# A change to a kernel

A Trainium2 kernel in raw Bass. Each change is traced through the code before it is run; then its result is given, and at the end why.

## The inputs

From the reference program:

~~~python
D_MODEL = 2048
BATCH = 1
SEQ = 256
DEPTH = 2
CHUNK = 64
N_META = 16
Q_BLOCK = 128
N_MIXERS = 2
RMS_EPS = 1e-6
DA_HEADS = 8
DA_HEAD_DIM = D_MODEL // (2 * DA_HEADS)
DA_V_DIM = 2 * DA_HEAD_DIM
ROPE_THETA = 500000.0
ROPE_DIM = DA_HEAD_DIM // 4
POOL_WINDOWS = (2, 4, 8, 16)
POOL_GROUPS = len(POOL_WINDOWS)
POOL_GROUP_DIM = D_MODEL // POOL_GROUPS
N_ATTN_LAYERS = (DEPTH + 1) // 2
N_POOL_LAYERS = DEPTH // 2
DEPTH_2 = 1
PLE_DIM = 256
NORM_EPS = 1e-6
RW_HEADS = 16
RW_HEAD_DIM = 64
RW_WIDTH = RW_HEADS * RW_HEAD_DIM
RW_DECAY_LORA = 64
RW_A_LORA = 64
RW_GATE_LORA = 160
RW_GN_EPS = 64e-5
RW_COLS = 3 * RW_WIDTH + RW_DECAY_LORA + RW_A_LORA + RW_GATE_LORA
RW_SPLITS = (RW_WIDTH, 2 * RW_WIDTH, 3 * RW_WIDTH, 3 * RW_WIDTH + RW_DECAY_LORA, 3 * RW_WIDTH + RW_DECAY_LORA + RW_A_LORA)
MLA_HEADS = 8
MLA_Q_RANK = 512
MLA_KV_RANK = 512
MLA_NOPE = 128
MLA_ROPE = 64
MLA_V = 128
MLA_COLS = MLA_Q_RANK + MLA_KV_RANK + MLA_ROPE
ROPE_BASE = 10000.0
D_FF = 5632
def setup_inputs(seed=0):
    out = dict(first_inputs(seed))
    for name, value in second_inputs(seed + 1).items():
        if name != "x":
            out[name + "_2"] = value
    return out
def setup_inputs(seed=0):
    import zlib
    import numpy as np
    out = dict(_drawn_inputs(seed))
    spreads = {}
    factors = {'pre_mix_norm_2': 2.904,
     'rw_w2_2': 8.0,
     'rw_k_k_2': 7.636,
     'rw_lnx_w_2': 35.959,
     'rw_lnx_b_2': 36.711,
     'mla_q_norm_2': 8.0,
     'mla_kv_norm_2': 8.0,
     'post_mix_norm_2': 5.35,
     'pre_ffn_norm_2': 4.68,
     'conv_b_2': 4.758,
     'post_ffn_norm_2': 22.845,
     'ple_norm_2': 30.396}
    for name, (base, spread) in spreads.items():
        noise = np.random.default_rng([zlib.crc32(name.encode()), seed]).standard_normal(out[name].shape)
        drawn = base * np.exp(spread * noise) if base else spread * noise
        out[name] = __import__('jax').numpy.asarray(drawn.astype(out[name].dtype))
    for name, factor in factors.items():
        out[name] = (out[name] * factor).astype(out[name].dtype)
    return out
~~~

## The kernel

This version passes the check below. Parts that the changes do not touch are left out, as marked.

~~~python
from contextlib import ExitStack
import math
import numpy as np
import concourse.bass as bass
from concourse import mybir
F32 = mybir.dt.float32
F32R = mybir.dt.float32r
I32 = mybir.dt.int32
ALU = mybir.AluOpType
ACT = mybir.ActivationFunctionType
AX = mybir.AxisListType
P = 128
D = 2048
META = 16
SEQ = 256
# ... lines 16 to 18 left out
SLOT_N = 512
# ... lines 20 to 27 left out
RW_N = 64
# ... lines 29 to 32 left out
MLA_SCALE = 192 ** -0.5
# ... lines 34 to 46 left out
    ("lnx_w", 8), ("lnx_b", 8), ("q_norm", 4), ("kv_norm", 4), ("post_mix", 16), ("pre_ffn", 16),
    ("conv_w", 3 * 88), ("conv_b", 88), ("post_ffn", 16), ("inv_freq", 1), ("rope_sign", 1),
]
PARAM, N_PARAMS = {}, 0
for _name, _count in PARAMS_OF:
    PARAM[_name] = N_PARAMS
    N_PARAMS += _count
# ... lines 54 to 60 stand in the diff
        at[name] = (n, n + count)
        n += count
    return at, n
def stage_consts():
    def fill(table, parts):
        at, n = columns(table)
        out = np.zeros((P, n), np.float32)
        for name, (a, b) in at.items():
            out[:, a:b] = parts[name]
        return out
    p = np.arange(P)
    head = (p[:, None] // 64 == p[None, :] // 64).astype(np.float32)
    base = fill(CONSTS_OF, {"ident": np.eye(P), "ones": np.ones((P, P)), "head_ones": head})
    inv = np.float32(500000.0) ** (-np.arange(0, 32, 2, dtype=np.float32) / np.float32(32))
    ang = (np.arange(ROWS, dtype=np.float32)[:, None] * inv[None, :]).astype(np.float32)
    ang = ang[:, p % 16].T
    sign = np.where(p % 32 < 16, -1.0, 1.0)[:, None]
    first = fill(CONSTS_FIRST, {"rope_cos": np.cos(ang), "rope_sin": np.sin(ang) * sign})
    i, t = (p % 64)[:, None], np.arange(64)[None, :]
    parts = {"before": i < t, "upto": i <= t, "after": i > t, "eye": i == t}
# ... lines 81 to 87 stand in the diff
def at(value, i, step):
    return value if i is None else i * step + value
class Steps:
    def __init__(self, engine, sem):
        self.engine, self.sem, self.n, self.turn, self.per = engine, sem, 0, None, 0
    def did(self, instruction):
        instruction.then_inc(self.sem, 1)
        self.n += 1
        self.settle()
# ... lines 97 to 99 left out
        self.turn, self.per, self.start = turn, per, self.n
    def leave(self, turns):
        assert self.n - self.start == self.per, f"a turn has {self.n - self.start} steps"
        self.n = self.start + self.per * turns
        self.turn = None
class Chip:
    def __init__(self, nc, ctx):
# ... lines 107 to 115 left out
        self.consts = self.sb(ctx, "consts", [P, columns(CONSTS_OF)[1]])
        self.small = self.sb(ctx, "small", [P, 64])
        self.ps = ctx.enter_context(nc.psum_tensor("banks", [P, 8, 512], F32))
# ... lines 119 to 121 left out
    def sem(self, name):
        if name not in self.names:
            self.names[name] = self.ctx.enter_context(self.nc.semaphore(name))
        return self.names[name]
    def const(self, name):
        a, b = columns(CONSTS_OF)[0][name]
        return self.consts[:, a:b]
    def param(self, name, k, rows=P):
        return self.params[0:rows, PARAM[name] + k:PARAM[name] + k + 1]
def wide(table, n):
    return table.unsqueeze(1).to_broadcast([P, n, table.shape[1]])
# ... lines 133 to 147 left out
def products(c, pe, n, x, tiles, outs, cols, first, last, i=None, step=0, ready=None, each=False, before=None, halves=(0, 1), used=True, single=None):
# ... lines 149 to 224 left out
def sum_squares(c, pe, acc, bank, cols, ready, value, done):
    pe.wait_ge(ready, value)
    n = cols.stop - cols.start
    for j in range(4):
        m = pe.matmul(c.ps[:, bank, 0:n], c.const("ones"), acc[:, j, cols], start=j == 0, stop=j == 3)
    m.then_inc(done, 1)
def root(c, act, bank, out, cols, ready, value, done, width=D, eps="eps", at=0):
    act.wait_ge(ready, value)
    act.activation(out[:, cols], c.ps[:, bank, at:at + cols.stop - cols.start], ACT.Sqrt,
                   bias=c.eps[eps], scale=1.0 / width).then_inc(done, 1)
# ... lines 235 to 254 left out
def begin_act(c, act, cols, g_pre):
# ... lines 256 to 263 left out
    act.copy(c.small[:, 4:5], c.eps["eps"])
# ... lines 265 to 282 left out
def boundary_dve(c, dve, st, t, b, norm, cols, g_pre, between, gained=None):
    dve.wait_ge(c.sem("root_done"), norm + 1)
    st.did(dve.reciprocal(t["rs"][:, cols], t["sd"][:, cols]))
# ... lines 286 to 367 left out
def h_sums_pe(c, pe, cols, squares):
    pe.wait_ge(c.sem("squares_ready"), squares)
    for bank, a, part in spare(cols):
        m = pe.matmul(c.ps[:, bank, a:a + part.stop - part.start], c.const("ones"), c.y[:, 0, part], start=True, stop=True)
    m.then_inc(c.sem("stats_done"), 1)
def pre_root_act(c, act, t, norm, cols):
    act.wait_ge(c.sem("stats_done"), norm + 1)
    for bank, a, part in spare(cols):
        m = act.activation(t["sd"][:, part], c.ps[:, bank, a:a + part.stop - part.start], ACT.Sqrt, bias=c.eps["eps"], scale=1.0 / D)
    m.then_inc(c.sem("root_done"), 1)
def pre_root_dve(c, dve, st, t, norm, cols):
    dve.wait_ge(c.sem("root_done"), norm + 1)
    st.did(dve.reciprocal(t["rs"][:, cols], t["sd"][:, cols]))
# ... lines 381 to 394 left out
def y_sums_begin_pe(c, pe, t, base, cols, bank, a):
    pe.wait_ge(c.sem("y_added"), Y_ADDED * (base // 4) + (3 if base == 12 else 4))
    for j in range(2 if base == 12 else 1):
        pe.matmul(c.ps[:, bank, a:a + cols.stop - cols.start], c.const("ones"), t["acc"][:, j, cols], start=j == 0, stop=False)
def y_sums_end_pe(c, pe, t, base, cols, bank, a):
    for j in range(4):
        pe.wait_ge(c.sem("y_squared"), Y_SQUARED * (base // 4) + 3 + j + 1)
        m = pe.matmul(c.ps[:, bank, a:a + cols.stop - cols.start], c.const("ones"), t["sq"][:, j, cols], start=False, stop=j == 3)
# ... lines 403 to 420 left out
def gained(c, act, chunk, j, cols, g_post, src):
    k = 4 * chunk + j
    return act.activation(c.y[:, k, cols], src, ACT.Copy, scale=c.param(g_post, k))
def sqrt_table(c, act):
    act.activation(c.small[:, 5:6], c.small[:, 4:5], ACT.Sqrt)
def y_take_act(c, act, chunk, done, cols, base, t, g_post):
    n, half = cols.stop - cols.start, 4 * (chunk % 2)
    bank = lambda j: c.ps[:, half + j, 0:n]
    if chunk == 2:
        act.wait_ge(c.sem("y_added"), Y_ADDED * (base // 4) + 1)
    if chunk < 3:
        act.wait_ge(c.sem("slot_used"), done)
        act.activation((t["sq"] if chunk else t["acc"])[:, :, cols], c.ps[:, half:half + 4, 0:n], ACT.Square).then_inc(c.sem("y_squared"), 1)
# ... lines 434 to 439 left out
    for j in range(4):
# ... lines 441 to 444 left out
        act.activation(t["sq"][:, j, cols], bank(j), ACT.Square).then_inc(c.sem("y_squared"), 1)
# ... lines 446 to 450 left out
def y_add_dve(c, dve, chunk, cols, base, t):
# ... lines 452 to 455 left out
    dve.tensor_tensor(t["acc"][:, :, cols], t["acc"][:, :, cols], t["sq"][:, :, cols], ALU.add).then_inc(c.sem("y_added"), 1)
# ... lines 457 to 477 left out
SCALE = 128 ** -0.5
# ... lines 479 to 493 left out
    sp.dma_start(t["first"][:], a["consts_first"]).then_inc(c.sem("consts_in"), 16)
    slot(3)
def attn_pe(c, t, pe):
    ps, S = c.ps, c.sem
# ... lines 498 to 515 left out
    def begin_sums():
        pe.wait_ge(S("consts_in"), 32)
        pe.wait_ge(S("squares_ready"), 1)
        for j in range(2):
            m = pe.matmul(ps[:, 7, 0:ROWS], c.const("ones"), c.y[:, j, :], start=j == 0, stop=j == 1)
        m.then_inc(S("stats_done"), 1)
        pe.wait_ge(S("lam_steps"), 1)
        pe.matmul(ps[:, 4, 0:2], c.const("ones"), t["lam"][:, 0:2], start=True, stop=True).then_inc(S("lam_steps"), 1)
    def head(h, i, proj, cur, old):
# ... lines 525 to 564 left out
        if old:
# ... lines 566 to 569 left out
            for j in range(tiles):
                m = pe.matmul(ps[:, 5 if cur else 7, 0:ROWS], c.const("ones"), t["osq"][:, j, :], start=j == 0, stop=j == tiles - 1)
# ... lines 572 to 579 left out
        if cur:
# ... lines 581 to 583 left out
            idt = c.const("ident")
# ... lines 585 to 604 left out
def attn_act(c, t, act):
    ps, S = c.ps, c.sem
    begin_act(c, act, slice(0, ROWS), "pre0")
    def head(h, i, proj, cur, old):
# ... lines 609 to 616 left out
        if h == 0:
            root(c, act, 7, t["sd"], slice(0, ROWS), S("stats_done"), 1, S("root_done"))
# ... lines 619 to 622 left out
        if cur:
# ... lines 624 to 629 left out
            for comp in range(2):
                if comp and proj:
                    sp(6)
                for q, a, b, keys in BLOCKS:
                    s = SCORES_AT[q]
                    m = act.activation(t["p"][a:b, comp, q, 0:keys], ps[a:b, 4 + comp, s:s + keys], ACT.Exp,
                                       bias=t["st"][a:b, 6 + 3 * comp + q:7 + 3 * comp + q], scale=SCALE,
# ... lines 637 to 649 left out
        if old:
            w("osum_done", h - 1)
            act.activation(t["so"][:], ps[:, 5 if cur else 7, 0:ROWS], ACT.Sqrt, bias=c.eps["eps"],
# ... lines 653 to 676 left out
    S = c.sem
# ... lines 678 to 683 left out
def attn_dve(c, t, dve, st):
    ps, S = c.ps, c.sem
# ... lines 686 to 693 left out
    first, _ = columns(CONSTS_FIRST)
    cos = t["first"][0:32, first["rope_cos"][0]:first["rope_cos"][1]]
    sin = t["first"][0:32, first["rope_sin"][0]:first["rope_sin"][1]]
    wide32 = lambda x, n: x.unsqueeze(1).to_broadcast([32, n, ROWS])
# ... lines 698 to 706 left out
    def head(h, i, proj, cur, old):
# ... lines 708 to 710 left out
        if proj:
# ... lines 712 to 715 left out
            if h == 0:
                dve.wait_ge(S("root_done"), 1)
                st.did(dve.reciprocal(t["rs"][:], t["sd"][:]))
# ... lines 719 to 734 left out
                m = dve.tensor_reduce(t["st"][a:b, q:q + 4:3], ps[a:b, 4:6, s:s + keys], AX.X, ALU.max)
            st.did(m)
            dve.tensor_scalar(t["st"][:, 6:12], t["st"][:, 0:6], -SCALE, None, ALU.mult).then_inc(S("negmax_ready"), 1)
# ... lines 738 to 748 left out
        if cur:
# ... lines 750 to 754 left out
            st.did(dve.reciprocal(t["st"][:, 18:24], t["st"][:, 12:18]))
            st.did(dve.tensor_scalar(t["st"][:, 21:24], t["st"][:, 21:24], t["lam"][:, 4:5], None, ALU.mult))
# ... lines 757 to 783 left out
        if old:
            w("oroot_done", h - 1)
            st.did(dve.reciprocal(t["ro"][:], t["so"][:]))
# ... lines 787 to 810 left out
    S = c.sem
# ... lines 812 to 840 left out
POOL_FROM = [ROWS - SEQ - width for width in POOL_WINDOWS]
def mid_act(c, t, act):
    S = c.sem
# ... lines 844 to 846 left out
    root(c, act, 0, t["sd"], R, S("stats_done"), 2, S("root_done"))
# ... lines 848 to 874 left out
    root(c, act, 0, t["sd"], BOTH, S("stats_done"), 4, S("root_done"))
    split_hi(c, act, n0 + 18)
    boundary_act(c, act, 2, BOTH, "pre_mix", {1: lambda: split_hi(c, act, FIRST_SLOT["rw_down"] + 3)})
def mid_pool(c, t, pool, st, a):
    S = c.sem
    R = slice(0, ROWS)
    for g, width in enumerate(POOL_WINDOWS):
# ... lines 882 to 885 left out
        src, flip, f = u, 0, POOL_FROM[g]
        for n in range(g + 1):
            s, dst = 2 ** n, t["sums"][flip]
            pool.tensor_copy(dst[:, :, f:f + s], src[:, :, f:f + s])
            st.did(pool.tensor_tensor(dst[:, :, f + s:], src[:, :, f + s:], src[:, :, f:ROWS - s], ALU.add))
            src, flip = dst, 1 - flip
        if g:
            pool.wait_ge(S("mixed_ready"), g)
        st.did(pool.tensor_scalar(t["mixed"][:, :, BOTH], src[:, :, BOTH], 1.0 / width, None, ALU.mult))
# ... lines 895 to 897 left out
    S, ps = c.sem, c.ps
# ... lines 899 to 948 left out
CHUNKS = SEQ // RW_N
# ... lines 950 to 952 left out
def angles_begin_dve(c, t, dve, st):
    parts = (6.28125, 2029 * 2.0 ** -20, 2 * math.pi - 6.28125 - 2029 * 2.0 ** -20)
# ... lines 955 to 960 left out
    for part in parts:
        st.did(dve.scalar_tensor_tensor(out=x[:], in0=turns[:], scalar=-part, in1=x[:], op0=ALU.mult, op1=ALU.add))
# ... lines 963 to 967 left out
    st.did(dve.scalar_tensor_tensor(out=x[:], in0=x[:], scalar=math.pi / 2, in1=t["turn"][:], op0=ALU.add, op1=ALU.subtract))
    dve.tensor_scalar(x[:], x[:], pi, -pi, ALU.min, ALU.max).then_inc(c.sem("angles_ready"), 1)
def shifted(c, dve, st, t, half, tiles, mu, mu_at, out, taken, split=None, behind=None):
# ... lines 971 to 980 left out
        lo_part(c, dve, behind, 0)
    for j in range(tiles):
        m = dve.scalar_tensor_tensor(out=out[:, j, :], in0=out[:, j, :], scalar=c.param(mu, mu_at + j),
                                     in1=z[:, j, 1:257], op0=ALU.mult, op1=ALU.add)
    m.then_inc(c.sem(taken + "_out"), 1)
    dve.wait_ge(c.sem(taken + "_out"), turn)
# ... lines 987 to 1002 stand in the diff
    ps, S = c.ps, c.sem
    first_two_pe(c, pe, FIRST_SLOT["rw_down"], c.xa, 2, BOTH, 3, [(banks(c, 0, SEQ)[:3], BOTH), (banks(c, 1, SEQ), BOTH)])
    t4 = lambda s: [(k, 4 * s + k) for k in range(4)]
    ones = c.const("head_ones")
    at_, cuts = [slice(0, 64), slice(64, 128)], [slice(64 * x, 64 * x + 64) for x in range(CHUNKS)]
    def head_sums(src, bank, done):
        for j in range(4):
            m = pe.matmul(ps[:, bank + j // 2, 256 * (j % 2):256 * (j % 2) + 256], ones, src[:, j, :], start=True, stop=True)
        m.then_inc(S(done), 1)
    for b in range(2):
# ... lines 1013 to 1015 left out
        for s in range(4 if b else 0):
            products(c, pe, n + s, c.xa, t4(s), banks(c, 1, SEQ), BOTH, s == 0, s == 3)
            if s == 0:
                pe.wait_ge(S("centred_squared"), 1)
                norm_sums(c, pe, t, t["sq"], "vars_done")
            if s == 2:
                norm_back(c, pe, t, t["sq"], 2)
        def small(slot, parts):
# ... lines 1024 to 1026 left out
            for j in range(4):
                a = slice(j * P, j * P + P)
                for w, y, z in ((w_hi, x_hi, 0), (w_hi, x_lo, 1), (w_lo, x_hi, 2)):
                    for bank, k, x, rows, first, last in parts:
                        out = ps[:, bank + j // 2, 256 * (j % 2):256 * (j % 2) + 256]
                        m = pe.matmul(out, w[rows, k, a], y[rows, x, :], start=first and z == 0, stop=last and z == 2)
# ... lines 1033 to 1037 left out
        for s in range(4):
            if s == 1:
# ... lines 1040 to 1043 left out
                norm_sums(c, pe, t, t["bon"], "kk_summed")
# ... lines 1045 to 1047 left out
            if s == 3:
                norm_back(c, pe, t, t["bon"], 2 * b + 1)
        small(n + 9, [(0, 1, 1, slice(0, P), True, False), (0, 2, 2, slice(0, P), False, True)])
        pe.wait_ge(S("rw_taken"), 3 * b + 2)
        for s in range(4):
            products(c, pe, n + 10 + s, c.xa, t4(s), banks(c, 1, SEQ), BOTH, s == 0, s == 3)
            if s == 2:
                pe.wait_ge(S("bonus_in"), b + 1)
                head_sums(t["bon"], 2, "bonus_summed")
# ... lines 1057 to 1059 left out
        def grams(src, base):
            for j in range(4):
                for x in range(CHUNKS):
                    for p in range(2):
                        u = unit(j, x // 2, p)
                        m = pe.matmul(ps[at_[x % 2], base + u // 4, 128 * (u % 4):128 * (u % 4) + 128],
                                      src[at_[p], j, cuts[x]], t["ar"][at_[p], j, x, :], start=True, stop=True)
# ... lines 1067 to 1083 left out
        for level in range(1, 6):
            v = 2 * (5 * b + level - 1)
            pe.wait_ge(S("masked_ready"), 5 * b + level)
            if level == 1:
                pe.wait_ge(S("grams_taken"), 3 * b + 2)
            for g in range(2):
                if level > 1:
# ... lines 1091 to 1097 left out
            if level == 1:
                pe.wait_ge(S("grams_taken"), 3 * b + 3)
            for g in range(2):
                pe.wait_ge(S("t_ready"), v + g + 1)
                for u in range(8 * g, 8 * g + 8):
                    for q in range(2):
                        cut = slice(64 * (u % 8), 64 * (u % 8) + 64)
                        if level < 5:
# ... lines 1106 to 1110 left out
        for src, base in ((t["bt"], 0), (t["kt"], 2), (t["v"], 4)):
            for j in range(4):
                for cc in range(2):
                    out = ps[:, base + j // 2, 128 * (2 * (j % 2) + cc):128 * (2 * (j % 2) + cc) + 128]
                    part = src[:, j, 128 * cc:128 * cc + 128]
                    if base == 4:
                        m = pe.matmul(out, part, mask_of(t, "centre"), start=True, stop=True)
                    else:
                        m = pe.transpose(out, part, c.const("ident"))
# ... lines 1120 to 1130 left out
        for x in range(CHUNKS):
            q, cc, v = x % 2, x // 2, CHUNKS * b + x
            own = [(p, j, unit(j, cc, p), 4 * p + j, slice(64 * j, 64 * j + 64)) for j in range(4) for p in range(2)]
            if x:
                pe.wait_ge(S("state_ready"), 3 * b + x)
                for p, j, u, u8, cut in own:
                    m = pe.matmul(ps[at_[q], 4 + p, cut], t["ar"][at_[p], j, x, 0:64], t["state"][at_[p], j, :], start=True, stop=True)
# ... lines 1138 to 1141 left out
                for p, j, u, u8, cut in own:
                    m = pe.matmul(ps[at_[p], 2, cut], t["state"][at_[p], j, :], t["ar"][at_[p], j, x, 64:128], start=True, stop=True)
# ... lines 1144 to 1146 left out
            for p, j, u, u8, cut in own:
                rhs = t["pb"][at_[q], u8, :] if x else t["la"][at_[q], u, :]
# ... lines 1149 to 1152 left out
            if x < CHUNKS - 1:
                for pair in range(0, 8, 2):
                    for p, j, u, u8, cut in own[pair:pair + 2]:
                        pe.matmul(ps[at_[p], 1, cut], t["nb"][at_[q], u, :], t["sa"][at_[q], u8, :], start=True, stop=False)
# ... lines 1157 to 1159 left out
            for pair in range(0, 8, 2):
                for p, j, u, u8, cut in own[pair:pair + 2]:
                    pe.matmul(ps[at_[p], 3, cut], t["sa"][at_[q], u8, :], t["mr"][at_[q], u, :], start=True, stop=False)
# ... lines 1163 to 1165 left out
def rw_act(c, t, act):
    ps, S = c.ps, c.sem
# ... lines 1168 to 1171 left out
    first = FIRST_SLOT["rw_half0"]
# ... lines 1173 to 1182 left out
    for b in range(2):
# ... lines 1184 to 1190 left out
        for bank, out, name in ((0, t["w"], "w0"), (2, t["a"], "a0")):
            for j in range(4):
                m = act.activation(out[:, j, :], ps[:, bank + j // 2, 256 * (j % 2):256 * (j % 2) + 256], ACT.Sigmoid,
                                   bias=c.param(name, 4 * b + j))
        m.then_inc(S("wa_taken"), 1)
        act.wait_ge(S("rw_taken_out"), 3 * b + 1)
        if b:
            act.wait_ge(S("rw_out"), 1)
        for j in range(4):
            act.activation(t["bon"][:, j, :], t["k"][:, j, :], ACT.Square, scale=c.param("k_k", 4 * b + j))
        for j in range(4):
            m = act.activation(t["kk"][:, j, :], t["k"][:, j, :], ACT.Copy, scale=c.param("k_k", 4 * b + j))
# ... lines 1203 to 1209 stand in the diff
        act.activation(t["w"][:], t["w"][:], ACT.Exp, scale=-DECAY)
        act.activation(t["cs"][:], t["tt4"], ACT.Exp, scale=-DECAY).then_inc(S("act_step"), 1)
        act.wait_ge(S("act_step"), b + 2)
        act.activation(t["tt4"], t["tt4"], ACT.Exp, scale=DECAY).then_inc(S("exps_ready"), 1)
        split_hi(c, act, n + 10)
        split_hi(c, act, n + 11)
        act.wait_ge(S("slot_used"), n + 10)
# ... lines 1217 to 1220 left out
        act.copy(t["bon"][:], half(2)).then_inc(S("bonus_taken"), 1)
        split_hi(c, act, n + 15)
        split_hi(c, act, n + 16)
        for level in range(1, 6):
            for g in range(2):
                v = 2 * (5 * b + level - 1) + g + 1
                act.wait_ge(S("tm_done"), v)
                act.copy(t["tt"][:, 8 * g:8 * g + 8, :], ps[:, g, :].rearrange("p (u i) -> p u i", u=8)).then_inc(S("t_ready"), 1)
            if level == 1:
                split_hi(c, act, n + 17)
            if level == 3:
                split_hi(c, act, n + 18)
            if level == 5:
# ... lines 1234 to 1241 left out
        for x in range(CHUNKS):
            q, v = slice(64 * (x % 2), 64 * (x % 2) + 64), CHUNKS * b + x + 1
            act.wait_ge(S("sa_done"), v)
            act.copy(t["sa"][q], ps[q, 0, :].rearrange("p (u i) -> p u i", u=8)).then_inc(S("sa_taken"), 1)
            act.wait_ge(S("yt_done"), v)
            act.copy(t["yt"][:, :, 64 * x:64 * x + 64], ps[:, 3, 0:256].rearrange("p (j i) -> p j i", j=4)).then_inc(S("yt_copied"), 1)
            if x == 2:
                split_hi(c, act, n + 21)
        act.wait_ge(S("yt_added"), 3 * (b + 1))
# ... lines 1251 to 1257 stand in the diff
    pool.wait_ge(S("stats_done"), 5)
    pool.wait_ge(S("x_ready"), x_before(3))
    pool.dma_start(t["masks"][:], a["consts_rw"]).then_inc(S("consts_rw_in"), 16)
    masks, _ = columns(CONSTS_RW)
    k_a = PARAM["k_a"]
    st.did(pool.tensor_scalar(c.small[:, 8:16], c.params[:, k_a:k_a + 8], -1.0, 1.0, ALU.mult, ALU.add))
    for b in range(2):
# ... lines 1265 to 1279 left out
        for level in range(1, 6):
            if level > 1:
                pool.wait_ge(S("tm_done"), 2 * (5 * b + level - 1))
            mask = t["masks"][:, masks[f"level{level}"][0]:masks[f"level{level}"][1]]
            pool.tensor_tensor(t["lm"][:], t["ll"][:], wide(mask, 16), ALU.mult).then_inc(S("masked_ready"), 1)
def rw_dve(c, t, dve, st):
    ps, S = c.ps, c.sem
    n = FIRST_SLOT["rw_down"]
    masks, _ = columns(CONSTS_RW)
    mask = lambda name, k=16: wide(t["masks"][:, masks[name][0]:masks[name][1]], k)
# ... lines 1290 to 1295 left out
    st.did(dve.reciprocal(t["rs"][:, BOTH], t["sd"][:, BOTH]))
# ... lines 1297 to 1312 left out
    for b in range(2):
# ... lines 1314 to 1322 left out
        src, dst, other = t["w"][:], t["cs"][:], t["tt4"]
        for level in range(6):
            s, a, d = 2 ** level, by_chunk(src), by_chunk(dst)
            dve.tensor_copy(d[:, :, 0:s], a[:, :, 0:s])
            st.did(dve.tensor_tensor(d[:, :, s:], a[:, :, s:], a[:, :, 0:RW_N - s], ALU.add))
            src, dst, other = dst, other, dst
            if level in (0, 2):
# ... lines 1330 to 1337 stand in the diff
        dve.wait_ge(S("key_scaled"), b + 1)
        shifted(c, dve, st, t, 1, 4, "mu_rkv", 4 * b, t["r"], "rw_taken", n + 10, n + 11)
        lo_part(c, dve, n + 11, 1)
        dve.wait_ge(S("norm_spread"), 2 * b + 1)
        st.did(dve.tensor_tensor(t["kk"][:], t["kk"][:], half(2), ALU.mult))
        for j in range(4):
            m = dve.scalar_tensor_tensor(out=t["bon"][:, j, :], in0=t["r"][:, j, :], scalar=c.param("r_k", 4 * b + j),
# ... lines 1345 to 1354 left out
        dve.tensor_copy(t["ends"][:], t["cs"][:].rearrange("p j (x i) -> p j x i", x=CHUNKS)[:, :, :, RW_N - 1])
# ... lines 1356 to 1379 left out
        for level in range(1, 6):
            for g in range(2):
                v = 2 * (5 * b + level - 1) + g + 1
                dve.wait_ge(S("xy_done"), v)
                us = slice(8 * g, 8 * g + 8)
                if level < 5:
# ... lines 1386 to 1389 left out
            if level == 1:
                split_lo(c, dve, n + 16)
            elif level < 4:
                lo_part(c, dve, n + 17, level - 2)
            else:
                lo_part(c, dve, n + 18, level - 4)
            if level == 2:
                kept_take(c, dve, t, 6 * b + 1)
            if level == 4:
                kept_take(c, dve, t, 6 * b + 2)
        split_lo(c, dve, n + 19)
        st.did(dve.tensor_tensor(t["bon"][:], t["bon"][:], t["v"][:], ALU.mult))
# ... lines 1402 to 1407 left out
        for x in range(CHUNKS):
            q, v = slice(64 * (x % 2), 64 * (x % 2) + 64), CHUNKS * b + x + 1
            if x:
                dve.wait_ge(S("p_done"), 3 * b + x)
                dve.tensor_tensor(t["pb"][q].rearrange("p (q j) i -> p q j i", q=2), lv[q, :, :, x // 2, :],
# ... lines 1413 to 1415 left out
            if x < CHUNKS - 1:
                end = t["ends"][:, :, x:x + 1].to_broadcast([P, 4, RW_N])
                grown = ps[:, 1, 0:256].rearrange("p (j i) -> p j i", j=4)
                dve.wait_ge(S("ds_done"), 3 * b + x + 1)
                if x:
                    st.did(dve.tensor_tensor(t["state"][:], t["state"][:], grown, ALU.add))
                    grown = t["state"][:]
                dve.tensor_tensor(t["state"][:], grown, end, ALU.mult).then_inc(S("state_ready"), 1)
# ... lines 1424 to 1429 left out
            if x:
                y_added(x)
            if x == 1:
                lo_part(c, dve, n + 20, 1)
            if x == 2:
                lo_part(c, dve, n + 21, 0)
            if x == 3:
# ... lines 1437 to 1443 stand in the diff
    st.did(dve.tensor_tensor(t["yt"][:], t["yt"][:], c.ps[:, 2:4, :].rearrange("p b (j r) -> p (b j) r", j=2), ALU.mult))
    for j in range(4):
        m = dve.tensor_scalar(t["yt"][:, j, :], t["yt"][:, j, :], c.param("lnx_w", 4 * b + j),
                              c.param("lnx_b", 4 * b + j), ALU.mult, ALU.add)
    m.then_inc(c.sem("rw_normed"), 1)
def rw_gated(c, t, pool, st, b):
    pool.wait_ge(c.sem("rw_normed"), b + 1)
    st.did(pool.tensor_tensor(t["yt"][:], t["yt"][:], t["bon"][:], ALU.add))
# ... lines 1452 to 1455 left out
def mla_pe(c, t, rw, pe):
    ps, S = c.ps, c.sem
    n = FIRST_SLOT["mla_in"]
    low_bank = lambda x: ps[:, 4 - 4 * x, SEQ:2 * SEQ]
    def low_sums(x):
        pe.wait_ge(S("low_squared"), x + 2)
        tiles = 4 if x else 1
        for j in range(tiles):
            m = pe.matmul(low_bank(x), c.const("ones"), t["sq4"][:, j, :], start=j == 0, stop=j == tiles - 1)
        m.then_inc(S("low_summed"), 1)
    for x in range(2):
# ... lines 1467 to 1470 left out
        for s in range(4):
# ... lines 1472 to 1474 left out
            if s == x == 0:
                pe.wait_ge(S("centred_squared"), 2)
                norm_sums(c, pe, rw, rw["sq"], "vars_done")
            if (x, s) == (0, 2):
                norm_back(c, pe, rw, rw["sq"], 4)
# ... lines 1480 to 1492 left out
    def v_turned(x):
        pe.wait_ge(S("up_taken"), x + 1)
        for j in range(4):
            for kb in range(2):
                m = pe.transpose(ps[:, V_BANK[x] + kb, P * j:P * j + P], t["vt4"][:, j, P * kb:P * kb + P], c.const("ident"))
        m.then_inc(S("v_turned"), 1)
    def scores(h):
        e, bank = h % 2, h % 2
        rows = slice(64 * e, 64 * e + 64)
        for b in range(2):
            out = ps[:, bank, SEQ * b:SEQ * b + P * (b + 1)]
            pe.matmul(out, t["qn"][:, h, P * b:P * b + P], t["kn"][:, h, 0:P * (b + 1)], start=True, stop=False)
            m = pe.matmul(out, t["qp"][rows, h // 2, P * b:P * b + P], t["kpe"][rows, 0:P * (b + 1)], start=False, stop=True)
        m.then_inc(S("mla_scores"), 1)
    def turned(h):
        bank = 2 + h % 2
        pe.wait_ge(S("mla_probs"), h + 1)
        pe.transpose(ps[:, bank, 0:P], t["pm"][:, h % 2, 0, 0:P], c.const("ident"))
        pe.transpose(ps[:, bank, P:2 * P], t["pm"][:, h % 2, 1, 0:P], c.const("ident"))
        pe.transpose(ps[:, bank, 2 * P:3 * P], t["pm"][:, h % 2, 1, P:2 * P], c.const("ident")).then_inc(S("mla_turned"), 1)
# ... lines 1513 to 1536 left out
def mla_act(c, t, rw, act):
    ps, S = c.ps, c.sem
    n = FIRST_SLOT["mla_in"]
    def low_root(x):
        act.wait_ge(S("low_summed"), x + 1)
        act.activation(t["low_rs"][:, x, :], ps[:, 4 - 4 * x, SEQ:2 * SEQ], ACT.Sqrt, bias=c.eps["eps"], scale=1.0 / 512).then_inc(S("low_rooted"), 1)
    for m in range(2, 10):
        split_hi(c, act, n + m)
        if m == 2:
            rw_root(c, rw, act, 1)
# ... lines 1547 to 1581 left out
    def exps(h):
# ... lines 1583 to 1585 left out
        for i, (b, a, z, keys) in enumerate(MLA_BLOCKS):
            m = act.activation(t["pm"][a:z, h % 2, b, 0:keys], ps[a:z, h % 2, SEQ * b:SEQ * b + keys], ACT.Exp,
                               bias=t["ms"][a:z, h % 2, 2 + b:3 + b], scale=MLA_SCALE, accum_out=t["ms"][a:z, h % 2, 4 + b:5 + b])
# ... lines 1589 to 1606 left out
def mla_pool(c, t, rw, pool, st):
    rw_gated(c, rw, pool, st, 1)
# ... lines 1609 to 1611 left out
def mla_dve(c, t, rw, dve, st):
    ps, S = c.ps, c.sem
# ... lines 1614 to 1622 left out
    rw_finish(c, rw, dve, st, 1, lambda m: split_lo(c, dve, n + m))
# ... lines 1624 to 1642 left out
    st.did(dve.reciprocal(t["low_rs"][:, 0, :], t["low_rs"][:, 0, :]))
# ... lines 1644 to 1646 left out
    for x in range(7):
# ... lines 1648 to 1658 left out
        if x == 1:
            dve.wait_ge(S("low_rooted"), 2)
            st.did(dve.reciprocal(t["low_rs"][:, 1, :], t["low_rs"][:, 1, :]))
# ... lines 1662 to 1681 left out
    def probs(h):
        dve.wait_ge(S("mla_exps"), h + 1)
        ms = t["ms"][:, h % 2, :]
        st.did(dve.reciprocal(ms[:, 6:8], ms[:, 4:6]))
# ... lines 1686 to 1711 left out
    S = c.sem
# ... lines 1713 to 1727 left out
        first = n + 8 + 12 * (k - 2)
# ... lines 1729 to 1736 left out
def mix_act(c, t, act):
    S = c.sem
# ... lines 1739 to 1756 left out
        first = n + 8 + 12 * (k - 2)
# ... lines 1758 to 1768 left out
    root(c, act, 0, t["sd"], BOTH, S("stats_done"), 6, S("root_done"))
# ... lines 1770 to 1772 left out
    S, ps = c.sem, c.ps
# ... lines 1774 to 1796 left out
        first = n + 8 + 12 * (k - 2)
# ... lines 1798 to 1818 left out
def ffn_pe(c, t, pe):
    S = c.sem
# ... lines 1821 to 1842 left out
    def ple(half):
# ... lines 1844 to 1846 left out
        for chunk in range(2):
# ... lines 1848 to 1851 left out
            for tile, rows in enumerate(ROW_TILES):
                out = c.ps[:, E_BANK[2 * half + chunk] + tile, :]
                for k in range(2):
                    pe.matmul(out, t["ple_hi"][:, k, rows], w_hi[:, 2 * k + chunk, :], start=k == 0, stop=False)
                    pe.matmul(out, t["ple_hi"][:, k, rows], w_lo[:, 2 * k + chunk, :], start=False, stop=False)
                    m = pe.matmul(out, t["ple_lo"][:, k, rows], w_hi[:, 2 * k + chunk, :], start=False, stop=k == 1)
# ... lines 1858 to 1870 left out
    def gate(slot, chunk, s, which=None):
# ... lines 1872 to 1875 left out
        parts = [(c.ps[:, GATE_BANK[chunk] + tile, :], tile, slice(0, SLOT_N)) for tile in range(2)]
        if chunk == 3:
            parts[1:] = [(c.ps[:, LAST_BANK[z], 0:SEQ], 1, cols) for z, cols in enumerate(LAST_PARTS)]
# ... lines 1879 to 1885 left out
        if which is not None:
            pe.wait_ge(S("lo_done"), 2 * n + 2)
            return tile_products(parts[which], range(4))
        for half in range(2):
            pe.wait_ge(S("lo_done"), 2 * n + half + 1)
            ks = range(2 * half, 2 * half + 2)
            if slot == half == 0:
                pe.wait_ge(S("x_hi_ready"), KT * 4 + 1)
                for out, tile, cols in parts:
# ... lines 1895 to 1897 left out
                for out, tile, cols in parts:
# ... lines 1899 to 1902 left out
            for part in parts:
# ... lines 1904 to 1915 left out
    def turned(tile):
        for x in range(4):
            pe.wait_ge(S("ple_gated"), (1, 2, 2, 3, 3, 4, 5, 6)[4 * tile + x])
            for k in range(4):
                out = c.ps[:, H_BANK[4 * tile + x], P * k:P * k + P]
                turn = c.h[:, 4 * x + k, META + P * tile:META + P * tile + P]
                if (tile, x) in BY_DIAGONAL:
                    m = pe.matmul(out, turn, c.const("ident"), start=k == 0, stop=False)
                else:
                    m = pe.transpose(out, turn, c.const("ident"))
# ... lines 1926 to 1942 left out
GATE_BANK, E_BANK = [2, 0, 4, 6], [0, 4, 0, 6]
# ... lines 1944 to 1957 left out
    at = {"sum": 34, "root": 36, "rs": 38}[what] + tile
    return c.small[:, at:at + 1]
def conv_param(c, tap, tile, i):
    first = PARAM["conv_b"] if tap == 3 else PARAM["conv_w"] + 88 * tap
    return c.params[:, bass.ds(at(first + tile, i, 4), 1)] if i is not None else c.params[:, first + tile:first + tile + 1]
def ffn_act(c, t, act):
    S = c.sem
    n = FIRST_SLOT["ffn"]
    def scaled(x, f, i):
# ... lines 1967 to 1969 left out
        for j in range(4):
            tile = 44 * x + 4 * f + j
            m = act.activation(t["conv"][x][:, j, :], t["up"][x][:, j, 2:], ACT.Identity,
                               bias=conv_param(c, 3, tile, i), scale=conv_param(c, 2, tile, i))
# ... lines 1974 to 2012 left out
    def taken(x):
# ... lines 2014 to 2017 left out
        act.activation((t["sq"] if x else t["acc"])[:, :, BOTH], y, ACT.Square).then_inc(S("y_squared"), 1)
# ... lines 2019 to 2036 left out
    for j in range(4):
# ... lines 2038 to 2041 left out
        act.activation(t["sq"][:, j, BOTH], c.y[:, 12 + j, BOTH], ACT.Square).then_inc(S("y_squared"), 1)
    with_gain(2)
    root(c, act, 4, t["sd"], BOTH, S("stats_done"), 8, S("root_done"), at=SEQ)
# ... lines 2045 to 2055 left out
    def squared(x, tile, cols=None):
        aside = (t["acc"], t["sq"], t["tmp"], t["ff"])[x][:].rearrange("p k r -> p (k r)")[:, of_chunk(tile)]
# ... lines 2058 to 2061 left out
    def rooted(tile):
        act.wait_ge(S("squares_ready"), 5 + tile)
        act.activation(row_norm(c, "root", tile), row_norm(c, "sum", tile), ACT.Sqrt, bias=c.eps["eps"],
# ... lines 2065 to 2087 left out
    act.activation(c.small[:, 7:8], c.small[:, 4:5], ACT.Sqrt)
# ... lines 2089 to 2093 left out
    S = c.sem
# ... lines 2095 to 2103 left out
def ffn_dve(c, t, dve, st):
    S, ps = c.sem, c.ps
# ... lines 2106 to 2203 left out
        st.did(dve.scalar_tensor_tensor(out=t["ff"][:, 3, 0:SEQ], in0=part, scalar=1.0, in1=part, op0=ALU.mult, op1=ALU.mult,
                                        accum_out=row_sums(c, 4, 1)))
# ... lines 2206 to 2208 left out
    def reciprocal(tile):
        dve.wait_ge(S("root_done"), 9 + tile)
        st.did(dve.reciprocal(row_norm(c, "rs", tile), row_norm(c, "root", tile)))
# ... lines 2212 to 2230 left out
    reciprocal(0)
# ... lines 2232 to 2245 left out
    reciprocal(1)
    dve.tensor_scalar(diagonal(t), c.const("ident"), row_norm(c, "rs", 1), None, ALU.mult).then_inc(S("squares_ready"), 1)
# ... lines 2248 to 2258 left out
def program(nc, a):
    with ExitStack() as ctx:
        c = Chip(nc, ctx)
        c.turns, c.kept = {}, 0
        c.eps = {"eps": c.small[:, 0:1], "rw": c.small[:, 1:2]}
# ... lines 2264 to 2266 left out
        consts = c.sb(ctx, "consts_first", [P, columns(CONSTS_FIRST)[1]])
        rope = {f"{x}2": consts[:, a:a + SEQ] for x in ("cos", "sin") for a in [columns(CONSTS_FIRST)[0][f"rope_{x}"][0]]}
        with ExitStack() as first:
            c.xb = [c.sb(first, f"xb_{x}", [P, KT, ROWS], F32R) for x in ("hi", "lo")]
            with ExitStack() as scope:
# ... lines 2272 to 2276 left out
                t["attn"]["sd"] = t["attn"]["so"]
# ... lines 2278 to 2280 left out
                t["attn"]["sq"] = t["attn"]["a"][:, 0:4 * ROWS].rearrange("p (k r) -> p k r", k=4)
            with ExitStack() as scope:
                t["mid"] = place(scope, [
                    ("acc", [P, 4, ROWS]), ("sq", [P, 4, ROWS]), ("tmp", [P, 4, ROWS]),
# ... lines 2285 to 2290 left out
                m["rs"], m["sd"], m["first"], m["mixed"] = m["rs_mid"], m["sd_mid"], consts, m["sq"]
        with ExitStack() as second:
            lasting = place(second, [("kpe", [P, SEQ]), ("rs_2", [P, ROWS]), ("sd_2", [P, ROWS])]) | rope
            lasting["rs"], lasting["sd"] = lasting["rs_2"], lasting["sd_2"]
            spare = c.y[:].rearrange("p k r -> p (k r)")[:, 8 * ROWS:]
            tiles = lambda x: x.rearrange("p (j r) -> p j r", j=4)
            units = lambda x: x.rearrange("p (u i) -> p u i", i=RW_N)
# ... lines 2298 to 2306 stand in the diff
                for n, name in enumerate(("bt", "kt", "v", "bon", "g", "r", "k", "a", "w", "cs", "kk")):
                    m[name] = tiles(flat[n])
                for n, name in enumerate(("la", "mr", "mk", "ll", "xx", "yy")):
                    m[name] = units(flat[5 + n])
                m["nb"], m["nk"], m["nv"] = m["ll"], m["xx"], units(spare[:, 0:4 * SEQ])
                m["yt"], m["sq"] = m["bt"], m["kt"]
                m["tt"], m["tt4"] = units(spare[:, 0:4 * SEQ]), tiles(spare[:, 0:4 * SEQ])
# ... lines 2314 to 2316 left out
            late = place(second, [(f"late_{n}", [P, 4, ROWS]) for n in ("acc", "sq", "tmp")])
            late = {n: late[f"late_{n}"] for n in ("acc", "sq", "tmp")}
# ... lines 2319 to 2342 left out
        S = c.sem
# ... lines 2344 to 2350 left out
        def _(pe):
# ... lines 2352 to 2355 left out
            rw_pe(c, t["rw"], pe)
            mla_pe(c, t["mla"], t["rw"], pe)
# ... lines 2358 to 2360 left out
        def _(act):
# ... lines 2362 to 2366 left out
            rw_act(c, t["rw"], act)
            mla_act(c, t["mla"], t["rw"], act)
# ... lines 2369 to 2371 left out
        def _(dve):
# ... lines 2373 to 2377 left out
            rw_dve(c, t["rw"], dve, st)
            mla_dve(c, t["mla"], t["rw"], dve, st)
# ... lines 2380 to 2382 left out
        def _(pool):
# ... lines 2384 to 2386 left out
            rw_pool(c, t["rw"], pool, st, a)
            mla_pool(c, t["mla"], t["rw"], pool, st)
            ffn_pool(c, t["ffn"], pool, st, a)
def channels(v):
    return np.ascontiguousarray(v.reshape(-1, P).T)
def slots(w, cols=SLOT_N):
    k, n = w.shape
    s = w.reshape(k // (SLOT_K * P), SLOT_K, P, n // cols, cols).transpose(3, 0, 2, 1, 4)
    return np.ascontiguousarray(s).reshape(-1, P, SLOT_K, cols)
def pack_weights(x):
    out = np.zeros((N_SLOTS, P, SLOT_K, SLOT_N), np.float32)
    def put(name, parts):
        n = FIRST_SLOT[name]
        for part in parts:
# ... lines 2401 to 2404 left out
    put("attn_in", [slots(np.concatenate([w[:, a, h], w[:, a + 1, h]], 1)) for h in range(HEADS) for a in (0, 2)])
# ... lines 2406 to 2412 left out
    rw, mla, gate = w[:, :3360], w[:, 3360:4448], w[:, 4448:]
    pe = np.concatenate([np.arange(0, 16), np.arange(32, 48), np.arange(16, 32), np.arange(48, 64)])
    down = np.zeros((D, SLOT_N), np.float32)
    down[:, 0:288] = rw[:, 3072:]
# ... lines 2417 to 2419 left out
    for b in range(2):
        n = FIRST_SLOT[f"rw_half{b}"]
        s = slice(512 * b, 512 * b + 512)
        for r, first in ((1, n), (0, n + 5), (2, n + 10)):
            out[first:first + 4] = slots(rw[:, RW_WIDTH * r:][:, s])
# ... lines 2425 to 2431 left out
    put("mla_q", [slots(np.concatenate([q[:, :, 0:128].reshape(512, -1), q[:, :, 128:][:, :, pe].reshape(512, -1)], 1))])
    kv = x["mla_w_kv_up_2"][0].reshape(512, MLA_HEADS, 256)
    put("mla_kv", [slots(np.concatenate([kv[:, :, 0:128].reshape(512, -1), kv[:, :, 128:].reshape(512, -1)], 1))])
    branch = np.concatenate([x["w_branch_rw_2"][0], x["w_branch_mla_2"][0]], 0)
    whole = lambda m: np.ascontiguousarray(m.reshape(KT, P, P).transpose(1, 0, 2)).reshape(1, P, SLOT_K, SLOT_N)
# ... lines 2437 to 2462 left out
def pack_params(x):
    out = np.zeros((P, N_PARAMS), np.float32)
# ... lines 2465 to 2476 left out
    put("mu_lora", channels(np.concatenate([mu[3072:], np.zeros(96, np.float32)])))
    for name, of in (("w0", "rw_w0_2"), ("a0", "rw_a0_2"), ("k_k", "rw_k_k_2"), ("k_a", "rw_k_a_2"), ("lnx_w", "rw_lnx_w_2"),
                     ("lnx_b", "rw_lnx_b_2"), ("r_k", "rw_r_k_2"), ("q_norm", "mla_q_norm_2"), ("kv_norm", "mla_kv_norm_2"),
                     ("post_mix", "post_mix_norm_2"), ("pre_ffn", "pre_ffn_norm_2"), ("conv_b", "conv_b_2"),
                     ("post_ffn", "post_ffn_norm_2")):
# ... lines 2482 to 2484 left out
    p = np.arange(P)
    put("inv_freq", (np.float32(10000.0) ** (-(2 * ((p % 16) + 16 * (p // 32 % 2))).astype(np.float32) / np.float32(64)))[:, None])
    put("rope_sign", np.where(p % 32 < 16, -1.0, 1.0)[:, None])
    return out
def kernel(**inputs):
    import concourse.bacc as bacc
    from concourse.bass_utils import run_bass_kernel_spmd
    x = {n: np.asarray(v) for n, v in inputs.items()}
    base, first, rw = stage_consts()
    rows = np.concatenate([x["meta_tokens"], x["x"][0]], 0)
    arrays = {
        "weights": pack_weights(x), "params": pack_params(x), "consts": base, "consts_first": first, "consts_rw": rw,
        "h0": np.ascontiguousarray(rows.reshape(ROWS, KT, P).transpose(2, 1, 0)),
        "ple_in": np.ascontiguousarray(x["p_2"][0, 0].reshape(SEQ, 2, P).transpose(2, 1, 0)),
        "ple_gain": np.ascontiguousarray(x["ple_norm_2"][0].reshape(2, 2 * SLOT_N)),
        "positions": np.ascontiguousarray(x["positions_2"]),
# ... lines 2501 to 2508 left out
    return np.ascontiguousarray(out).reshape(1, SEQ, D)
~~~

## The check

Each version is built for the chip and then run in the instruction-level simulator with its race detector on. The run must end, and the outputs must be finite and agree with the reference within bounds. A version can fail by a data race, a semaphore race, a deadlock, NaN or inf, wrong values, a read of memory that it has not written, or a refusal by the build. The simulator fills memory that was never written with NaN and refuses most reads of bytes that still belong to an earlier tile.

## Change 1, to the kernel above

~~~diff
--- before.py
+++ after.py
@@ -54,7 +54,7 @@
 CONSTS_OF = [("ident", 128), ("ones", 128), ("head_ones", 128)]
 CONSTS_FIRST = [("rope_cos", ROWS), ("rope_sin", ROWS)]
 CONSTS_RW = [("before", 64), ("upto", 64), ("after", 64), ("eye", 64), ("level0_t", 64)] + [
-    (f"level{n}", 64) for n in range(6)] + [("head_sel", 40), ("centre", 128)]
+    (f"level{n}", 64) for n in range(6)] + [("head_sel", 64), ("centre", 128)]
 def columns(table):
     at, n = {}, 0
     for name, count in table:
@@ -81,7 +81,7 @@
     for n in range(6):
         b = 2 ** n
         parts[f"level{n}"] = (i // (2 * b) == t // (2 * b)) & (i // b % 2 == 1) & (t // b % 2 == 0)
-    parts["head_sel"] = 8 + p[:, None] // 64 == np.arange(40)[None, :]
+    parts["head_sel"] = p[:, None] // 64 == np.arange(64)[None, :]
     parts["centre"] = np.eye(P) - head / RW_N
     parts["level0_t"] = (t // 2 == i // 2) & (t % 2 == 1) & (i % 2 == 0)
     return base, first, fill(CONSTS_RW, parts)
@@ -987,16 +987,23 @@
 def mask_of(t, name):
     a, b = columns(CONSTS_RW)[0][name]
     return t["masks"][:, a:b]
+def selector(t, n):
+    at = columns(CONSTS_RW)[0]
+    assert at["level5"][1] == at["head_sel"][0] and n <= RW_N // 2
+    return t["masks"][:, at["head_sel"][0] - n:at["head_sel"][1] - n]
 def norm_sums(c, pe, t, src, done):
-    for j in range(4):
-        m = pe.matmul(c.ps[0:32, 2, 0:SEQ], mask_of(t, "head_sel")[:, 8 - 2 * j:40 - 2 * j], src[:, j, :], start=j == 0, stop=j == 3)
+    for j in (0, 2, 1, 3):
+        first, of_pair = 64 * (j // 2), 2 * (j % 2)
+        m = pe.matmul(c.ps[first:first + 64, 2, 0:SEQ], selector(t, of_pair), src[:, j, :],
+                      start=j % 2 == 0, stop=j % 2 == 1)
     m.then_inc(c.sem(done), 1)
 def norm_back(c, pe, t, src, count):
     pe.wait_ge(c.sem("norm_inverted"), count)
-    for j in range(4):
+    for j in (0, 2, 1, 3):
+        rows, unit_ = slice(64 * (j // 2), 64 * (j // 2) + 64), 64 * (j // 2) + 2 * (j % 2)
         for p in range(2):
-            spread = c.const("ident")[0:32, 2 * j + p:2 * j + p + 1].to_broadcast([32, 64])
-            m = pe.matmul(c.ps[64 * p:64 * p + 64, 2 + j // 2, 256 * (j % 2):256 * (j % 2) + 256], spread, src[0:32, 0, :],
+            spread = c.const("ident")[rows, unit_ + p:unit_ + p + 1].to_broadcast([64, 64])
+            m = pe.matmul(c.ps[64 * p:64 * p + 64, 2 + j // 2, 256 * (j % 2):256 * (j % 2) + 256], spread, src[rows, 0, :],
                           start=True, stop=True)
     m.then_inc(c.sem("norm_spread"), 1)
 def rw_pe(c, t, pe):
@@ -1203,7 +1210,7 @@
         m.then_inc(S("kk_squared"), 1)
         split_hi(c, act, n + 7)
         act.wait_ge(S("kk_summed"), b + 1)
-        act.activation(t["bon"][0:32, 0, :], ps[0:32, 2, 0:SEQ], ACT.Sqrt).then_inc(S("kk_rooted"), 1)
+        act.activation(t["bon"][:, 0, :], ps[:, 2, 0:SEQ], ACT.Sqrt).then_inc(S("kk_rooted"), 1)
         split_hi(c, act, n + 8)
         split_hi(c, act, n + 9)
         act.wait_ge(S("logs_ready"), b + 1)
@@ -1251,7 +1258,7 @@
         act.activation(t["sq"][:], t["yt"][:], ACT.Square).then_inc(S("centred_squared"), 1)
 def rw_root(c, t, act, b):
     act.wait_ge(c.sem("vars_done"), b + 1)
-    act.activation(t["sq"][0:32, 0, :], c.ps[0:32, 2, 0:SEQ], ACT.Sqrt, bias=c.eps["rw"][0:32],
+    act.activation(t["sq"][:, 0, :], c.ps[:, 2, 0:SEQ], ACT.Sqrt, bias=c.eps["rw"],
                    scale=1.0 / RW_N).then_inc(c.sem("vars_rooted"), 1)
 def rw_pool(c, t, pool, st, a):
     S = c.sem
@@ -1330,8 +1337,8 @@
                 split_lo(c, dve, n + (7 if level == 0 else 8))
             if level == 1:
                 dve.wait_ge(S("kk_rooted"), b + 1)
-                st.did(dve.tensor_scalar(t["bon"][0:32, 0, :], t["bon"][0:32, 0, :], 1e-12, None, ALU.max))
-                dve.reciprocal(t["bon"][0:32, 0, :], t["bon"][0:32, 0, :]).then_inc(S("norm_inverted"), 1)
+                st.did(dve.tensor_scalar(t["bon"][:, 0, :], t["bon"][:, 0, :], 1e-12, None, ALU.max))
+                dve.reciprocal(t["bon"][:, 0, :], t["bon"][:, 0, :]).then_inc(S("norm_inverted"), 1)
         dve.tensor_tensor(t["w"][:], src, t["w"][:], ALU.subtract).then_inc(S("logs_ready"), 1)
         split_lo(c, dve, n + 9)
         dve.wait_ge(S("slot_used"), n + 9)
@@ -1437,7 +1444,7 @@
                 lo_part(c, dve, n + 21, 1)
 def rw_finish(c, t, dve, st, b, split):
     dve.wait_ge(c.sem("vars_rooted"), b + 1)
-    dve.reciprocal(t["sq"][0:32, 0, :], t["sq"][0:32, 0, :]).then_inc(c.sem("norm_inverted"), 1)
+    dve.reciprocal(t["sq"][:, 0, :], t["sq"][:, 0, :]).then_inc(c.sem("norm_inverted"), 1)
     split(3)
     split(4)
     dve.wait_ge(c.sem("norm_spread"), 2 * b + 2)
@@ -2298,9 +2305,9 @@
             with ExitStack() as scope:
                 m = t["rw"] = place(scope, [
                     ("masks", [P, columns(CONSTS_RW)[1]]), ("lora_hi", [P, 3, SEQ], F32R), ("lora_lo", [P, 3, SEQ], F32R),
-                    ("ar_flat", [P, 4 * 4 * 2 * RW_N]), ("pb", [P, 8, RW_N]), ("sa", [P, 8, RW_N]), ("state", [P, 4, RW_N]),
-                    ("ends", [P, 4, 4])] + [(f"rw_tile{n}", [P, 4 * SEQ]) for n in range(11)])
+                    ("ar_flat", [P, 4 * 4 * 2 * RW_N]), ("pb", [P, 8, RW_N]), ("sa", [P, 8, RW_N]), ("state", [P, 4, RW_N])] + [(f"rw_tile{n}", [P, 4 * SEQ]) for n in range(11)])
                 m.update(lasting)
+                m["ends"] = m["sd"][:, SEQ:SEQ + 16].rearrange("p (j x) -> p j x", j=4)
                 m["ar"] = m["ar_flat"].rearrange("p (j x s) -> p j x s", j=4, x=CHUNKS)
                 m["lora"] = m["ar_flat"][:, 0:3 * SEQ].rearrange("p (j r) -> p j r", j=3)
                 flat = [m[f"rw_tile{n}"][:] for n in range(11)]
~~~

### Trace

1. The hunks in order.
 - `CONSTS_RW`: `head_sel` grows from 40 to 64 columns, so `masks` grows by 24 columns.
 - `stage_consts`: `head_sel` becomes `p // 64 == column`, with no offset of 8.
 - `selector`, `norm_sums`, `norm_back`: the sums go to partitions 0-63 and 64-127 of bank 2, columns 0-255; `norm_back` reads `src[rows, 0, :]` with K=64.
 - `rw_act`: the kk square root covers all 128 partitions of `bon[:, 0, :]`.
 - `rw_root`: the variance root covers 128 partitions, bias `c.eps["rw"]`.
 - `rw_dve`, `rw_finish`: max and reciprocals on 128 partitions.
 - `place`: `ends` leaves its own tile and becomes columns 256-271 of `sd`.

2. Layout of `masks`. `before`, `upto`, `after`, `eye`, `level0_t` take 0-319; `level0` to `level5` take 320-703; `head_sel` is 704-767; `centre` is 768-895. The assert in `selector` compares `level5` end 704 with `head_sel` start 704 and n ≤ 32; it holds for n = 0 and 2.

3. What does `selector(t, 2)` hold? It is columns 702-765: level5 columns 62 and 63, then `head_sel` columns 0-61. `level5` has b = 32: `(i // 64 == t // 64) & (i // 32 % 2 == 1) & (t // 32 % 2 == 0)`. For t = 62, 63, t // 32 = 1, so the last factor is false and both columns are zero. Column m of the slice for m ≥ 2 is `p // 64 == m - 2`, so heads land in columns 2 and 3. For n = 0 the heads land in 0 and 1. Zero elsewhere; the borrowed columns are sound.

4. The sums, by hand. j=0: first 0, n 0, start True. j=2: first 64, n 0, start True. j=1: first 0, n 2, stop. j=3: first 64, n 2, stop. Partitions 0, 1 hold heads of j=0; 2, 3 those of j=1; 64, 65 those of j=2; 66, 67 those of j=3. Does the second start clear the first group's bits? The Trainium skill's PSUM page says `first_mm` clears the bank over the quadrants the matmul writes. M=64 at partition 0 covers quadrants 0 and 1, and M=64 at 64 covers 2 and 3. They are independent, and the accumulate of j=1 finds its bits set. The increment is on j=3, last in issue; matmuls complete in program order, so it covers all. All K=128, so no row tile differs between them.

5. Does the wider write strike something live in bank 2 on partitions 32-127? For kk, `norm_back` later writes banks 2 and 3 over both partition halves, columns 0-511, and that existed before. Before `norm_sums(..., t["bon"], "kk_summed")`, bank 2's earlier contents are the a-gate values from `small`, read by ACT as `(2, t["a"], "a0")` over all partitions before `wa_taken`; the a read precedes the `bon` square on the ACT queue, and `kk_squared` is incremented afterwards by ACT. The wait before `norm_sums` lies in left-out lines, but the operand `bon` is made by ACT after the reads of bank 2 complete as signalled, and the earlier single-quadrant start also overwrote partitions 0-31 there. For `vars_done`, `pe.wait_ge(S("centred_squared"), 1)` orders behind ACT's square of `yt`. Bank 2 in the x loop holds `ps[at_[p], 2, cut]`, the state times r products, on both partition halves and columns 0-255; DVE takes them in `y_added`, and ACT waits `yt_added >= 3*(b+1)` before going on to the square of `yt`. So the bank is drained on all partitions before `centred_squared`.

6. `products(... banks(c, 1, SEQ) ...)` is interleaved with `norm_sums`. `banks` is left out; the first product set writes `banks(c, 0, SEQ)[:3]`. The old `norm_back` already wrote banks 2 and 3 whole during the s=2 or s=3 point of the same product groups, so those banks are not holding product accumulators there.

7. `norm_back`. For j=3, rows 64-127, unit_ 66, p=1: spread is `ident[64:128, 67:68]` broadcast to [64, 64]; it selects partition 67, which holds j=3, head half 1. For j=1, p=0: column 2, partition 2. All eight match step 4. Lhs and rhs start at the same partition, 0 or 64. Output `[64*p : 64*p+64]`, column tile 0 or 64. K=64 and M=64: legal positions.

8. Row tiles and banks. j=0 and j=1 use row tile 0 and write bank 2; j=2 and j=3 use row tile 64 and write bank 3 (2 + j//2). The Trainium skill's PSUM page says different row tiles may not write one bank × quadrant at once. Order 0, 2, 1, 3: j=0 bank 2, j=2 bank 3, j=1 bank 2 at row 0, j=3 bank 3 at row 64. Each bank meets one row tile only. And `norm_sums` in bank 2 is drained before `norm_inverted`. Neighbours: the next products are K=128 and go to other banks. Closed. Each matmul has start=True, and a cleared bit over earlier columns hurts nothing, since nothing accumulates.

9. NaN from unused partitions? `norm_sums` writes all 128 partitions of columns 0-255: rows 4-63 and 68-127 get 0 from zero selector columns. The kk root gives 0, max 1e-12, reciprocal 1e12: finite; times a zero of `ident` gives 0. The variance root gives sqrt(eps), finite. So 0 × 1e12 adds 0. The same held for the old rows 8-31.

10. Is `bon[:, 0, :]` overwritten too early? The root writes `bon` tile 0 on all partitions after `kk_summed`, whose matmuls read `src[:, j, :]` for every j; the increment is on the last matmul. DVE then waits `kk_rooted`. The `kk` values live in `t["kk"]`, not `bon`. `bon` is next rewritten by DVE with `r_k` after waiting `norm_spread`. Likewise `sq` = `kt`, read whole by `vars_done`. `c.eps["rw"]` is `c.small[:, 1:2]`; are partitions 32-127 written? The write is in left-out lines. `c.eps["eps"]` is used over 128 partitions, and `rw` before only on 0:32. Who fills column 1 is not printed; the old slice `[0:32]` of a [P,1] column suggests the full column exists, but this does not prove it.

11. `ends` in `sd`. `m.update(lasting)` precedes the new line, so `m["sd"]` is `sd_2`, [P, ROWS]. ROWS = META + SEQ = 272 (`POOL_FROM` uses ROWS - SEQ - width, and META + P * tile indexes h), so columns 256-271 are 16 wide: [P, 4, 4]. Is `sd_2` an AP or a handle? `m["sd"][:, SEQ:SEQ+16]` is indexed as a tile, and `.rearrange` on the AP is used elsewhere the same way. `t["ends"][:]` and `t["ends"][:, :, x:x + 1].to_broadcast` work on an AP, as with `t["bon"][:]`.

12. Who else uses `sd` columns 256-271? `BOTH` is the sequence slice, apparently 16-271 since POOL_FROM leaves the meta rows first; so columns 256-271 are used by the pre-rw norm. In `rw_dve`, `st.did(dve.reciprocal(t["rs"][:, BOTH], t["sd"][:, BOTH]))` reads `sd` at the start. `ends` is first written by `dve.tensor_copy(t["ends"][:], ...)` later on DVE. `st.did` increments a semaphore and `settle` waits on it, so the read completes. The ACT root that wrote `sd_2` is waited before the reciprocal (that root is in left-out lines). Next writer of `sd_2` is `mix_act`'s `root(..., t["sd"], BOTH, S("stats_done"), 6, ...)`, far after the last x loop: stats 6 needs DVE sums of squares after the mla phase. DVE's reads of `ends` for b=1 at x=2 precede that on the DVE queue, and `state_ready` completes them.

13. Does b=1 rewrite `ends` over a pending read? Same hazard as for the old tile: DVE queue and `state_ready` unchanged. Any name `sd` use in `mla`? `low_rs` is separate. Space: -64 bytes plus 96 bytes for `masks`, net +32 bytes per partition; small, and the total cannot be formed.

14. Weighing. No fault follows. The riskiest access is the 128-partition root with row-tiled `norm_back`; the bank number `2 + j // 2` keeps each row tile to its own bank, and the zero selector columns keep unused rows finite. The remaining doubt is the unseen fill of `small[:, 1:2]` and unseen users of bank 2. Forecast: it passes.

Verdict before the run: it passes the check (chance of passing: 80 in 100).

### Result

The version passed the check. It also gave the right result on a Trainium2 chip.

## Why change 1 passed

A near version failed with a data race:

~~~text
PsumBankConflict: PSUM bank conflict (core 0): PE WRITE(banks) and the earlier PE WRITE(banks) both use PSUM bank 2, partitions 0-31, and nothing orders them: the earlier instruction is PE instruction #7127 and engine PE is only synchronized with PE instructions through #7006. PSUM collision: two Tensor Engine matmuls from different row tiles (stationary operands at SBUF partitions 0 and 32, tiling mode 32x64) write the same PSUM bank quadrant (partitions 0-63 and 0-63) without ordering. The PE array runs different row tiles of one tiling mode concurrently; on trn2 this is NRT error 1004 (PSUM_COLLISION) at 4 or more fp32 columns per matmul and silently wrong sums at 1-2 columns.
[cut]
~~~

From that version to this one (the hunks that bear on the fault; 3 others are left out):

~~~diff
--- before.py
+++ after.py
@@ -988,14 +988,20 @@
     a, b = columns(CONSTS_RW)[0][name]
     return t["masks"][:, a:b]
+def selector(t, n):
+    at = columns(CONSTS_RW)[0]
+    assert at["level5"][1] == at["head_sel"][0] and n <= RW_N // 2
+    return t["masks"][:, at["head_sel"][0] - n:at["head_sel"][1] - n]
 def norm_sums(c, pe, t, src, done):
-    for j in range(4):
-        m = pe.matmul(c.ps[32 * j:32 * j + 32, 2, 0:SEQ], mask_of(t, "head_sel"), src[:, j, :], start=True, stop=True)
+    for j in (0, 2, 1, 3):
+        first, of_pair = 64 * (j // 2), 2 * (j % 2)
+        m = pe.matmul(c.ps[first:first + 64, 2, 0:SEQ], selector(t, of_pair), src[:, j, :],
+                      start=j % 2 == 0, stop=j % 2 == 1)
     m.then_inc(c.sem(done), 1)
 def norm_back(c, pe, t, src, count):
     pe.wait_ge(c.sem("norm_inverted"), count)
     for j in (0, 2, 1, 3):
-        rows = slice(32 * j, 32 * j + 32)
+        rows, unit_ = slice(64 * (j // 2), 64 * (j // 2) + 64), 64 * (j // 2) + 2 * (j % 2)
         for p in range(2):
-            spread = c.const("ident")[rows, 32 * j + p:32 * j + p + 1].to_broadcast([32, 64])
+            spread = c.const("ident")[rows, unit_ + p:unit_ + p + 1].to_broadcast([64, 64])
             m = pe.matmul(c.ps[64 * p:64 * p + 64, 2 + j // 2, 256 * (j % 2):256 * (j % 2) + 256], spread, src[rows, 0, :],
                           start=True, stop=True)
~~~

The easiest place to break is `norm_back`, where eight short matmuls write banks 2 and 3 with no wait between them. The rule comes from the Trainium skill's PSUM page and from the message: matmuls from different row tiles of one tiling mode must not write one bank and quadrant unordered.

The near version used `rows = slice(32 * j, 32 * j + 32)` and output bank `2 + j // 2`. So j=0 sat on row tile 0 and j=1 on row tile 32, and both wrote bank 2. The message names exactly that pair of start partitions, 0 and 32, in bank 2, and gives the mode as 32x64. Its order 0, 2, 1, 3 did not help, because nothing waits between the turns.

This version has `slice(64 * (j // 2), 64 * (j // 2) + 64)`. The row tile and the bank both follow `j // 2`: j=0 and 1 use row tile 0 and bank 2, j=2 and 3 use row tile 64 and bank 3. No bank meets two row tiles.

The sums moved to match. `selector(t, of_pair)` puts the heads of j=1 and j=3 on rows 2, 3 and 66, 67, and `unit_` reads those rows. The two accumulations in bank 2 lie on partitions 0-63 and 64-127, so by the same page neither start clears the other's bits.

The trace in hindsight. The forecast was right. Step 8 decided it: it set row tile against bank for every j and found one row tile per bank, which is the very property the near version lacked. Steps 3, 4 and 7 showed that the regrouped sums are still selected and spread from the right rows.



Steps 5, 6 and 8 leaned on left-out lines for the drain of bank 2 and for the banks of the neighbouring products, step 10 for the fill of `small[:, 1:2]`, and step 12 for the earlier writer of `sd_2`. The pass settles these in the simulator, which would have shown an unwritten bias or an unordered access. The correct chip result is consistent with them.

To carry over. When short-K matmuls are regrouped over partitions, list the operands' start partition (the row tile) beside the output bank for each one, and check that no bank and quadrant is written from two row tiles of one tiling mode without a wait or an explicit drain.
